# A change to a kernel

A Trainium2 kernel in Tile. Each change is traced through the code before it is run; then its result is given, and at the end why.

## The inputs

From the reference program:

~~~python
D_MODEL = 1024
BATCH = 1
SEQ = 256
DEPTH = 2
GRID_W = 64
CTX_LEN = 256
N_GROUPS = 4
GROUP_W = D_MODEL // 4
MIX_W = 4 * GROUP_W
SUB_W = GROUP_W // N_GROUPS
CHUNK = 128
POOL_WINDOWS = (2, 4, 8, 16)
MLA_HEADS = 4
QK_NOPE = 64
QK_ROPE = 32
V_HEAD = 64
QK_HEAD = QK_NOPE + QK_ROPE
Q_LORA = 3 * D_MODEL // 16
KV_LORA = D_MODEL // 8
ROPE_BASE = 10000.0
Q_BLOCK = 128
D_FF = 7 * D_MODEL // 2
N_EXPERTS = 8
TOP_K = 2
N_ADA = 6
EPS = 1e-6
N_DENSE = (DEPTH + 1) // 2
N_MOE = DEPTH // 2
OFF_A = 0
OFF_B = OFF_A + 2 * GROUP_W
OFF_CQ = OFF_B + GROUP_W
OFF_CKV = OFF_CQ + Q_LORA
OFF_CKR = OFF_CKV + KV_LORA
OFF_D = OFF_CKR + QK_ROPE
IN_W = OFF_D + GROUP_W
kernel_name = 'hybrid_parallel_groups_dit_block'
_drawn_inputs = setup_inputs
def setup_inputs(seed: int = 0) -> dict:
    key = jax.random.key(seed)
    ks = iter(jax.random.split(key, 40))
    def nrm(shape, scale):
        return jax.random.normal(next(ks), shape, jnp.float32) * scale
    def gain(shape, noise=0.02):
        return 1.0 + nrm(shape, noise)
    D = D_MODEL
    return {
        'x': nrm((BATCH, SEQ, D), 1.0),
        'c': nrm((BATCH, D), 1.0),
        'ctx': nrm((BATCH, CTX_LEN, D), 1.0),
        'c_ctx': nrm((D,), 1.0),
        'ada_w': nrm((DEPTH, D, N_ADA * D), 0.5 * D ** -0.5),
        'ada_b': nrm((DEPTH, N_ADA * D), 0.02),
        'norm1_g': gain((DEPTH, D)),
        'w_in': nrm((DEPTH, D, IN_W), D ** -0.5),
        'gmlp_norm_g': gain((DEPTH, GROUP_W)),
        'spatial_w': nrm((DEPTH, N_GROUPS, CHUNK, CHUNK), CHUNK ** -0.5),
        'spatial_b': gain((DEPTH, N_GROUPS, CHUNK)),
        'pool_w': nrm((DEPTH, N_GROUPS, SUB_W, SUB_W), SUB_W ** -0.5),
        'pool_scale': gain((DEPTH, GROUP_W), 0.1),
        'q_norm_g': gain((DEPTH, Q_LORA)),
        'w_uq': nrm((DEPTH, Q_LORA, MLA_HEADS * QK_HEAD), Q_LORA ** -0.5),
        'kv_norm_g': gain((DEPTH, KV_LORA)),
        'w_ukv': nrm((DEPTH, KV_LORA, MLA_HEADS * (QK_NOPE + V_HEAD)), KV_LORA ** -0.5),
        'qk_q_g': gain((DEPTH, QK_HEAD)),
        'qk_k_g': gain((DEPTH, QK_HEAD)),
        'fourier_w': nrm((DEPTH, GROUP_W, GROUP_W), GROUP_W ** -0.5),
        'w_out': nrm((DEPTH, MIX_W, D), MIX_W ** -0.5),
        'norm2_g': gain((DEPTH, D)),
        'ffn_w_gate': nrm((N_DENSE, D, D_FF), D ** -0.5),
        'ffn_w_up': nrm((N_DENSE, D, D_FF), D ** -0.5),
        'ffn_w_down': nrm((N_DENSE, D_FF, D), D_FF ** -0.5),
        'router_w': nrm((N_MOE, D, N_EXPERTS), D ** -0.5),
        'moe_w_gate': nrm((N_MOE, N_EXPERTS, D, D_FF), D ** -0.5),
        'moe_w_up': nrm((N_MOE, N_EXPERTS, D, D_FF), D ** -0.5),
        'moe_w_down': nrm((N_MOE, N_EXPERTS, D_FF, D), D_FF ** -0.5),
    }
def setup_inputs(seed=0):
    import zlib
    import numpy as np
    out = dict(_drawn_inputs(seed))
    spreads = {}
    factors = {'ctx': 5.045,
     'norm1_g': 4.306,
     'gmlp_norm_g': 8.0,
     'spatial_b': 8.0,
     'pool_scale': 2.672,
     'q_norm_g': 8.0,
     'kv_norm_g': 8.0,
     'qk_q_g': 8.0,
     'qk_k_g': 8.0,
     'norm2_g': 3.465}
    for name, (base, spread) in spreads.items():
        noise = np.random.default_rng([zlib.crc32(name.encode()), seed]).standard_normal(out[name].shape)
        drawn = base * np.exp(spread * noise) if base else spread * noise
        out[name] = jnp.asarray(drawn.astype(out[name].dtype))
    for name, factor in factors.items():
        out[name] = (out[name] * factor).astype(out[name].dtype)
    return out
~~~

## The kernel

This version passes the check below. Parts that the changes do not touch are left out, as marked.

~~~python
from contextlib import ExitStack
import numpy as np
import concourse.bass as bass
import concourse.bacc as bacc
import concourse.tile as tile
from concourse import mybir
from concourse.bass_utils import run_bass_kernel_spmd
F32 = mybir.dt.float32
F32R = mybir.dt.float32r
I32 = mybir.dt.int32
AF = mybir.ActivationFunctionType
ALU = mybir.AluOpType
AX = mybir.AxisListType
PSUM = bass.MemoryType.PSUM
D = 1024
T = 256
# ... lines 17 to 24 left out
for _n, _w in (("ident", 128), ("ones", 1), ("sel", 8), ("neghalf", 8), ("tri", 128), ("iota", 128), ("iota64", 128),
# ... lines 26 to 31 left out
for _n, _w in (("n1g", 8), ("n2g", 8), ("adab", 48), ("gmlp", 2), ("pscale", 2), ("qg", 2), ("kvg", 1)):
# ... lines 33 to 42 left out
def _consts():
# ... lines 44 to 46 left out
    put("ident", np.eye(128))
# ... lines 48 to 54 left out
    put("cs256", np.concatenate([np.cos(ang[:, 0::2]), np.sin(ang[:, 0::2]), np.cos(ang[:, 1::2]),
# ... lines 56 to 65 left out
    cosf = np.stack([cos, cos], axis=2).reshape(2, 128, 32)
    sinf = np.stack([-sin, sin], axis=2).reshape(2, 128, 32)
    put("cos", cosf.transpose(1, 0, 2).reshape(128, 64))
    put("sin", sinf.transpose(1, 0, 2).reshape(128, 64))
# ... lines 70 to 75 left out
    put("invc", ic.transpose(1, 0, 2).reshape(128, 512))
    e = np.arange(8)
    put("lt8", (e[None, :] < e[:, None]).astype(np.float32).reshape(1, 64))
    put("neghalf", -0.5)
    return c
def _pt(v):
    return v.reshape(-1, 128).T
def _layout(i):
    a = {}
    a["cst"] = _consts()
    a["cT"] = np.stack([_pt(i["c"][0]), _pt(i["c_ctx"])], axis=2).reshape(128, 16)
    tok = np.concatenate([i["x"][0], i["ctx"][0]], axis=0)
    a["xT"] = tok.reshape(2, 256, 8, 128).transpose(0, 3, 2, 1).reshape(2, 128, 2048)
    for l in range(2):
# ... lines 90 to 97 left out
        ps("adab", _pt(i["ada_b"][l]))
# ... lines 99 to 104 left out
        kv = i["w_ukv"][l].reshape(128, 4, 2, 64).transpose(0, 2, 1, 3).reshape(128, 512)
# ... lines 106 to 110 left out
        pb("ws", i["spatial_w"][l].transpose(2, 0, 1).reshape(128, 512))
        bs = np.repeat(i["spatial_b"][l].reshape(2, 2, 1, 128), 64, axis=2).reshape(2, 128, 128)
        pb("bs", bs.transpose(1, 0, 2).reshape(128, 256))
# ... lines 114 to 117 left out
        pb("wp", wp.reshape(128, 256))
        pb("wf", i["fourier_w"][l].reshape(2, 128, 256).transpose(1, 0, 2).reshape(128, 512))
        if l == 1:
            pb("rw", i["router_w"][0].reshape(8, 128, 8).transpose(1, 0, 2).reshape(128, 64))
# ... lines 122 to 126 left out
        cat = np.concatenate(cols, axis=1)
        wi = np.empty((5, 128, 2048), np.float32)
        cat = cat.reshape(8, 128, 5, 256)
        for u in range(5):
            c5 = cat[:, :, u]
            if u < 3:
                wi[u] = c5.reshape(8, 128, 2, 128).transpose(1, 2, 0, 3).reshape(128, 2048)
            else:
                wi[u] = c5.transpose(1, 0, 2).reshape(128, 2048)
        a[f"win{l}"] = wi
        a[f"wcq{l}"] = w[:, 768:896].reshape(8, 128, 128).transpose(1, 0, 2).reshape(128, 1024)
        w = i["w_out"][l]
        if l == 0:
            w = w.reshape(8, 128, 4, 2, 128).transpose(2, 1, 3, 0, 4)
# ... lines 141 to 147 stand in the diff
        o = np.empty((n, NCH, 3, 128, 2048), np.float32)
        if fm:
            for q, w in enumerate((g, u)):
                w = w.reshape(n, 8, 128, NCH, 2, 128).transpose(0, 3, 2, 4, 1, 5)
                o[:, :, q] = w.reshape(n, NCH, 128, 2048)
        else:
            w = np.stack([g, u]).reshape(2, n, 2, 4, 128, NCH, 256).transpose(1, 5, 2, 4, 3, 0, 6)
            o[:, :, :2] = w.reshape(n, NCH, 2, 128, 2048)
        o[:, :, 2] = d.reshape(n, NCH, 2, 128, 1024).transpose(0, 1, 3, 2, 4).reshape(n, NCH, 128, 2048)
        return o.reshape(n * NCH * 3, 128, 2048)
# ... lines 158 to 160 left out
def build(tc, I, out):
    nc = tc.nc
    V, S, G, PE = nc.vector, nc.scalar, nc.gpsimd, nc.tensor
# ... lines 164 to 168 left out
    per, per_close = pool("per", bufs=1, side="left")
    sm, sm_close = pool("sm", bufs=4, side="left")
    wps = []
    turns = {"raw": 0, "split": 0, "unit": 0}
    def weights(name, nraw, nw):
        wps.append((*pool(name, bufs=2, side="left"), nraw, nw))
# ... lines 175 to 184 left out
    def raw_unit(src, n=2048):
        turns["unit"] += 1
        i = turns["unit"] % (len(more) + sum(w[2] for w in wps))
        if i < len(more):
            r = more[i]()
            if isinstance(r, list):
                for k, h in enumerate(r):
                    nc.sync.dma_start(h, src[:, k * 1024:k * 1024 + 1024])
                return r
        else:
            wp, bufs = ring("raw")
            r = wp.tile([128, n], F32, tag="raw", bufs=bufs, name="raw")
        newest[:] = [nc.sync.dma_start(r, src).ins]
        return r
    def split(r):
        wp, bufs = ring("split")
        hi = wp.tile([128, 1024], F32R, tag="wh", bufs=bufs, name="wh")
        S.activation(hi, r, AF.Copy)
        lo = wp.tile([128, 1024], F32R, tag="wl", bufs=bufs, name="wl")
        V.tensor_tensor(out=lo, in0=r, in1=hi.bitcast(F32), op=ALU.subtract)
        return hi, lo
    def halves(src, n=2048):
        r = raw_unit(src, n)
        return [split(h) for h in (r if isinstance(r, list) else [r[:, a:a + 1024] for a in range(0, n, 1024)])]
    def mm3(o, wh, wl, rh, rl, start, stop, **kw):
        PE.matmul(o, wh, rh, start=start, stop=False, **kw)
        PE.matmul(o, wh, rl, start=False, stop=False, **kw)
        PE.matmul(o, wl, rh, start=False, stop=stop, **kw)
    def hilo(hi, lo, src):
        S.activation(hi, src, AF.Copy)
        V.tensor_tensor(out=lo, in0=src, in1=hi.bitcast(F32), op=ALU.subtract)
# ... lines 216 to 222 left out
    prb = [None, None]
    early = CST["tri"][0]
    nc.sync.dma_start(cT, I["cT"])
    nc.sync.dma_start(cst[:, :early], I["cst"][:, :early])
    nc.sync.dma_start(prs[0], I["prs0"])
    def load_prb(l):
        prb[l] = per.tile([128, NPRB], F32, tag="prb", name=f"prb{l}")
        nc.sync.dma_start(prb[l], I[f"prb{l}"])
    def ps_(l, n, a=0, w=1):
        return prs[l][:, PRS[n][0] + a:PRS[n][0] + a + w]
    def pb_(l, n):
        return prb[l][:, PRB[n][0]:PRB[n][1]]
    ident = C("ident")
    ones = C("ones")
    ada = [per.tile([128, 48, 2], F32, name=f"ada{l}") for l in range(2)]
    c32 = per.tile([128, 8, 32], F32, name="c32")
    V.memset(c32, 0.0)
    S.activation(c32[:, :, 0:2], cT, AF.Silu)
    def adav(l, j, kt, s):
        return ada[l][:, j * 8 + kt, s:s + 1]
# ... lines 243 to 245 left out
    def temps(name, **bufs):
        nonlocal tp_close, tq_close
        if tp_close is not None:
            tp_close()
            tq_close()
        tq, tq_close = pool(name + "q", bufs=1, side="right")
        tm, tp_close = pool(name, bufs=1, side="right")
        NB.update(bufs)
        tp.update({k: tq if k in ("t1", "t2") else tm for k in bufs})
    def t8(name, dt=F32R, shape=(128, 8, 256)):
        return a8.tile(list(shape), dt, tag="a8", name=name)
    def tt(tag, name, shape, dt=F32):
        return tp[tag].tile(list(shape), dt, tag=tag, bufs=NB[tag], name=name)
    def t4(name, shape=(128, 4, 256)):
        return tt("t4", name, shape)
    def t3(name):
        return tt("t3", name, (128, 2, 4, 96))
    def t2(name, shape=(128, 2, 256), dt=F32):
        return tt("t2", name, shape, dt)
    def t1(name, shape=(128, 256)):
        return tt("t1", name, shape)
    def ta(name, shape=(128, 256)):
        return tt("ta", name, shape)
# ... lines 269 to 306 stand in the diff
        n = len(ss)
        ps = PS()
        for kt in range(8):
            j = kt % 4
            for i, s in enumerate(ss):
                sq = t1("sq")
                S.activation(sq, xs[s][:, kt], AF.Square)
                PE.matmul(ps[32 * j:32 * j + 32, i * 256:i * 256 + 256], ones.to_broadcast([128, 32]), sq, start=kt < 4 and i == 0,
                          stop=kt >= 4 and i == n - 1, tile_position=(0, 32 * j), skip_group_check=True)
        sb = t2("ssb", (128, 512))
        S.activation(sb[:, :n * 256], ps[:, :n * 256], AF.Copy)
        pt = PS()
        for t in range(2 * n):
            PE.matmul(pt[:, t:t + 1], sb[:, t * 128:t * 128 + 128], C("sel", 0, 1), start=True, stop=True)
        r = rstd(pt[:, :2 * n], 2 * n, D)
        R = []
        for i in range(n):
            pr = PS()
            for t in range(2):
                PE.transpose(pr[:, t * 128:t * 128 + 128], r[:, 2 * i + t:2 * i + t + 1].to_broadcast([128, 128]), ident)
            R.append(tt("R", "R", (128, 256)))
            S.activation(R[i], pr[:, :256], AF.Copy)
# ... lines 329 to 335 stand in the diff
            t_ = t1("nm")
            V.scalar_tensor_tensor(t_, xs[s][:, kt], g[:, i:i + 1], R, op0=ALU.mult, op1=ALU.mult)
            sh = adav(l, jsh, kt, s)
            S.activation(hi[:, kt], t_, AF.Identity, bias=sh)
            if lo is not None:
                V.scalar_tensor_tensor(lo[:, kt], t_, sh, hi[:, kt].bitcast(F32), op0=ALU.add, op1=ALU.subtract)
    ALL = list(range(8))
    def fm(w, xhl, n=256, kts=range(8), ps=None):
        ps = PW() if ps is None else ps
        last = len(xhl) - 1
# ... lines 346 to 351 left out
    def tm(ws, xhl):
        pss = [PW() for _ in xhl]
# ... lines 354 to 365 left out
    def kv_in(l, st, ps_ckv, ps_g1, c0):
        st.ckvg = ta("ckvg")
        S.activation(st.ckvg, ps_ckv[:, c0:c0 + 256], AF.Copy, scale=ps_(l, "kvg"))
        sq = ta("ckvs")
        S.activation(sq, ps_ckv[:, c0:c0 + 256], AF.Square)
        st.g1 = ta("g1")
        V.tensor_copy(st.g1[64:96], ps_g1[64:96, c0:c0 + 256])
        ss = PS()
# ... lines 374 to 376 left out
        kp = PS()
        st.k = t3("k")
        for t in range(2):
            PE.transpose(kp[:, 32 * t:32 * t + 32], st.g1[64:96, t * 128:t * 128 + 128], ident[64:96, 64:96])
        for t in range(2):
            V.tensor_copy(st.k[:, t, :, 64:96], kp[:, None, 32 * t:32 * t + 32].to_broadcast([128, 4, 32]))
    def q_in1(l, st, ps_g1, c0):
        st.cq1s = ta("cq1s", (64, 256))
        S.activation(st.cq1s, ps_g1[:64, c0:c0 + 256], AF.Square)
        st.cq1g = ta("cq1g", (64, 256))
        V.tensor_scalar(st.cq1g, ps_g1[:64, c0:c0 + 256], ps_(l, "qg", 1)[:64], None, op0=ALU.mult)
    def q_in0(l, st, ps_cq, c0):
        sq = ta("cq0s")
        S.activation(sq, ps_cq[:, c0:c0 + 256], AF.Square)
        st.cq0g = ta("cq0g")
        S.activation(st.cq0g, ps_cq[:, c0:c0 + 256], AF.Copy, scale=ps_(l, "qg", 0))
        ss = PS()
# ... lines 394 to 397 left out
    def headnorm(z, g, rope):
        zf = z.rearrange("p t h d -> p (t h) d")
        sq = t3("hsq").rearrange("p t h d -> p (t h) d")
        S.activation(sq, zf, AF.Square)
        ss = sm.tile([128, 8], F32, tag="hss", name="hss")
        V.tensor_reduce(out=ss, in_=sq, axis=AX.X, op=ALU.add)
        r = rstd(ss, 8, 96)
        V.tensor_tensor(out=zf, in0=zf, in1=r[:, :, None].to_broadcast([128, 8, 96]), op=ALU.mult)
        V.tensor_tensor(out=zf, in0=zf, in1=g[:, None, :].to_broadcast([128, 8, 96]), op=ALU.mult)
        if rope:
            for t in range(2):
# ... lines 409 to 413 left out
                w = ta("rp", (128, 4, 32))
                w4 = w.rearrange("p h (a b f) -> p h a b f", a=2, b=2)
                for b in range(2):
                    V.tensor_tensor(out=w4[:, :, :, b, :], in0=z4[:, :, :, 1 - b, :],
                                    in1=s4[:, None, :, b, :].to_broadcast([128, 4, 2, 8]), op=ALU.mult)
                V.tensor_tensor(out=zr, in0=zr, in1=co[:, None, :].to_broadcast([128, 4, 32]), op=ALU.mult)
                V.tensor_tensor(out=zr, in0=zr, in1=w, op=ALU.add)
    def head_t(z, name, scale=1.0):
        dst = t4(name, (96, 4, 256))
        for h2 in range(2):
            ps = PS()
            pv = ps.rearrange("p (h t) -> p h t", h=2)
            for h in range(2):
                for t in range(2):
                    PE.transpose(pv[:96, h, t * 128:t * 128 + 128], z[:, t, 2 * h2 + h, :], ident)
            S.activation(dst[:, 2 * h2:2 * h2 + 2, :], pv[:96], AF.Copy, scale=scale)
        return dst
    def kv_up(l, st, rope):
        r, k = st.kr, st.k
        st.v = tt("v", "v", (128, 2, 256))
        for t in range(2):
            ps = PS()
            PE.matmul(ps, st.ckvg[:, t * 128:t * 128 + 128], pb_(l, "wukv"), start=True, stop=True)
            S.activation(k[:, t, :, :64], ps[:, :256].rearrange("p (h d) -> p h d", h=4), AF.Copy,
# ... lines 438 to 441 left out
    def q_up(l, st, rope):
        r = st.qr
        q = t3("q")
        for t in range(2):
            ps = PS()
            PE.matmul(ps[:, :384], st.cq0g[:, t * 128:t * 128 + 128], pb_(l, "wuq0"), start=True, stop=False)
            PE.matmul(ps[:, :384], st.cq1g[:, t * 128:t * 128 + 128], pb_(l, "wuq1")[:64], start=False, stop=True)
            S.activation(q[:, t].rearrange("p h d -> p (h d)"), ps[:, :384], AF.Copy, scale=r[:, t:t + 1])
        headnorm(q, pb_(l, "gq"), rope)
        st.qT = head_t(q, "qT", SCALE)
    def attend(st, keys):
        nk = 2 * len(keys)
        pts = {}
        def soft(h, t):
            sc = PSC()
# ... lines 457 to 463 stand in the diff
            V.reciprocal(m[:, 2:3], m[:, 1:2])
            V.tensor_scalar(p[:, :nk * 128], p[:, :nk * 128], m[:, 2:3], None, op0=ALU.mult)
            tr = PTR()
            for k in range(nk):
                PE.transpose(tr[:, k * 128:k * 128 + 128], p[:, k * 128:k * 128 + 128], ident)
            pts[h] = tb("pt", (128, 4, 128))
            S.activation(pts[h][:, :nk], tr.rearrange("p (k q) -> p k q", k=4)[:, :nk], AF.Copy)
        def soft2(pr, t):
            sc = PSC()
# ... lines 473 to 479 stand in the diff
            for j in range(2):
                a = slice(j * 256, j * 256 + 256)
                S.activation(p[:, a], sc[:, a], AF.Exp, bias=m[:, j:j + 1], accum_out=m[:, 2 + j:3 + j])
            V.reciprocal(m[:, 4:6], m[:, 2:4])
            p2 = p.rearrange("p (j k) -> p j k", j=2)
            V.tensor_tensor(out=p2, in0=p2, in1=m[:, 4:6, None].to_broadcast([128, 2, 256]), op=ALU.mult)
            tr = PTR()
            for k in range(4):
                PE.transpose(tr[:, k * 128:k * 128 + 128], p[:, k * 128:k * 128 + 128], ident)
            pt = tb("pt", (128, 4, 128))
            S.activation(pt.rearrange("p k q -> p (k q)"), tr, AF.Copy)
# ... lines 491 to 503 left out
        for pr in range(2):
            for t in range(2):
                if nk == 2:
                    steps.append(lambda pr=pr, t=t: (soft2(pr, t), mix(pr, t)))
                    continue
                steps.append(lambda pr=pr, t=t: soft(2 * pr, t))
                steps.append(lambda pr=pr, t=t: (soft(2 * pr + 1, t), mix(pr, t)))
# ... lines 511 to 527 left out
    def gate_mix(l, st):
        ss = sm.tile([128, 2], F32, tag="vss", name="vss")
        for t in range(2):
            S.activation(t1("vsq"), st.va[:, t], AF.Square, accum_out=ss[:, t:t + 1])
# ... lines 532 to 536 left out
        for b in range(2):
            ps = PS()
# ... lines 539 to 543 left out
            y = t1("ya", (128, 2, 128))
            V.scalar_tensor_tensor(y, ps[:, :256].rearrange("p (t c) -> p t c", t=2), ps_(l, "gmlp", b),
                                   bs[:, b, None, :].to_broadcast([128, 2, 128]), op0=ALU.mult, op1=ALU.add)
# ... lines 547 to 549 left out
    def pool_mix(l, st):
        z = st.z
        inv = C("invc").rearrange("p (b t) -> p b t", b=2)
        s2 = t2("s2", (128, 2, 272))
        s4 = t2("s4", (128, 2, 272))
        s8 = s2[:, 1]
        V.tensor_tensor(out=s2[:, :, 1:272], in0=z[:, :, 0:271], in1=z[:, :, 1:272], op=ALU.add)
        V.tensor_tensor(out=s4[:, :, 2:271], in0=s2[:, :, 1:270], in1=s2[:, :, 3:272], op=ALU.add)
        d = t2("df")
        V.tensor_tensor(out=d[:64, 0], in0=s2[:64, 0, 8:264], in1=inv[:64, 0], op=ALU.mult)
        V.tensor_tensor(out=d[64:, 0], in0=s4[64:, 0, 8:264], in1=inv[64:, 0], op=ALU.mult)
        V.tensor_tensor(out=s8[:, 4:269], in0=s4[:, 1, 2:267], in1=s4[:, 1, 6:271], op=ALU.add)
        V.tensor_tensor(out=d[64:, 1], in0=s8[64:, 4:260], in1=s8[64:, 12:268], op=ALU.add)
        V.tensor_tensor(out=d[64:, 1], in0=d[64:, 1], in1=inv[64:, 1], op=ALU.mult)
        V.tensor_tensor(out=d[:64, 1], in0=s8[:64, 8:264], in1=inv[:64, 1], op=ALU.mult)
        V.tensor_tensor(out=d, in0=d, in1=z[:, :, 8:264], op=ALU.subtract)
        wpl = pb_(l, "wp").rearrange("p (b d) -> p b d", b=2)
        for b in range(2):
            ps = PS()
            PE.matmul(ps[:, :256], wpl[:, b, :], d[:, b], start=True, stop=True)
            sc = ps_(l, "pscale", b)
            S.activation(st.mh[:, 2 + b], ps[:, :256], AF.Copy, scale=sc)
            V.scalar_tensor_tensor(st.ml[:, 2 + b], ps[:, :256], sc, st.mh[:, 2 + b].bitcast(F32), op0=ALU.mult,
                                   op1=ALU.subtract)
    def fourier_in(st, pz):
        zd = st.zd = t2("zd")
        z0 = t1("z0")
        S.activation(z0, pz[:, :256], AF.Copy)
        V.tensor_tensor(out=zd[:, 0], in0=z0, in1=pz[:, 256:], op=ALU.add)
        V.tensor_tensor(out=zd[:, 1], in0=z0, in1=pz[:, 256:], op=ALU.subtract)
    def fourier_mix(l, st):
        cs = C("cs256").rearrange("p (t f) -> p t f", t=2)
        y = t2("fy")
        for b in range(2):
            ps = PS()
            for t in range(2):
                PE.matmul(ps[:, t * 256:t * 256 + 256], st.zd[:, t, b * 128:b * 128 + 128], cs[:, t, :], start=True, stop=True)
            a = t2("fa", (128, 2, 128, 2))
            S.activation(a, ps.rearrange("p (r c j) -> p c j r", r=2, c=2), AF.Copy)
            p2 = PS()
# ... lines 590 to 593 left out
        for b in range(2):
            ps = PS()
# ... lines 596 to 598 left out
    def wout(l, s, st):
        def step(u):
            for m, w in enumerate(halves(I[f"wout{l}"][u])):
                d = 2 * u + m
                ps = PW()
# ... lines 604 to 607 left out
                V.scalar_tensor_tensor(x, ps[:, :256], adav(l, 2, d, s), x, op0=ALU.mult, op1=ALU.add)
        return [lambda u=u: step(u) for u in range(4)]
    KORD = [6, 7, 0, 1, 2, 3, 4, 5]
    def u_out(st, b, ps, c0):
        if b == 0:
            st.u = t2("u")
        S.activation(st.u[:, b], ps[:, c0:c0 + 256], AF.Gelu_apprx_tanh)
    def v_out(st, ps):
        st.va = t2("va")
        S.activation(st.va.rearrange("p t f -> p (t f)"), ps, AF.Gelu_apprx_tanh)
    def z_out(st, b, ps, c0):
        if b == 0:
            st.z = t2("z", (128, 2, 272))
            V.memset(st.z[:, :, 0:8], 0.0)
            V.memset(st.z[:, :, 264:272], 0.0)
        V.tensor_copy(st.z[:, b, 8:264], ps[:, c0:c0 + 256])
# ... lines 624 to 630 stand in the diff
    pq, pq_close = pool("pq0", bufs=1, space=PSUM)
    PB = lambda: pb.tile([128, 512], F32, tag="b", name="b")
    turn = [0]
    def PS():
        turn[0] += 1
        return PB() if turn[0] % 5 > 2 else pq.tile([128, 512], F32, tag="b0", bufs=3, name="b0")
    PSC = PTR = lambda: PS()
    PW = lambda: pq.tile([128, 512], F32, tag="w", bufs=3, name="w")
    x_, c_ = St(), St()
    for s in (0, 1):
        nc.sync.dma_start(xs[s], I["xT"][s])
    big = lambda: [t8("adaw", F32, (128, 2048))]
    adaw[0] = ada0_load(0, big())
    adaw[4] = ada0_load(4, big())
    rw0 = t8("rw0", F32, (128, 2048))
    nc.sync.dma_start(rw0, I["win0"][0])
    adaw[1] = ada0_load(1, [t4("adaw", (128, 1024)) for _ in range(2)])
    for u in (5, 2, 6):
        adaw[u] = ada0_load(u)
    adaw[3] = ada0_load(3, [t2("adaw", (128, 512)) for _ in range(4)])
    adaw[7] = ada0_load(7, [tt(k, "adaw", (128, 512)) for k in ("v", "v", "tb", "tb")])
    R = stats(0, 1)
    ada0_unit(0)
    ada0_unit(4)
    xhl = [(t8("xh0"), t8("xl0")), (t8("xh1"), t8("xl1"))]
    for a in range(4):
        if a:
            with tc.high_priority():
                ada0_unit(a)
                ada0_unit(4 + a)
        for s in (1, 0):
            modulate(0, "n1g", 0, 1, s, R[s], [2 * a, 2 * a + 1], *xhl[s])
        if a == 0:
            ws = [split(rw0[:, 0:1024]), split(rw0[:, 1024:2048])]
            pckv, pg1 = PW(), PW()
        fm(ws[0], xhl, kts=[2 * a, 2 * a + 1], ps=pckv)
        fm(ws[1], xhl, kts=[2 * a, 2 * a + 1], ps=pg1)
    nc.sync.dma_start(cst[:, early:], I["cst"][:, early:])
    load_prb(0)
    def w0_u():
        for b, w in enumerate(halves(I["win0"][1])):
# ... lines 672 to 674 left out
    def w0_v():
        pv = tm(halves(I["win0"][3]), xhl)
        v_out(x_, pv[0])
        v_out(c_, pv[1])
    def w0_z():
        pz = [fm(w, xhl) for w in halves(I["win0"][2])]
# ... lines 681 to 683 left out
    def w0_d():
        pd = tm(halves(I["win0"][4]), xhl)
        fourier_in(x_, pd[0])
        fourier_in(c_, pd[1])
    kv_in(0, c_, pckv, pg1, 256)
    kv_in(0, x_, pckv, pg1, 0)
    kv_up(0, c_, False)
    for st, c0 in ((x_, 0), (c_, 256)):
        q_in1(0, st, pg1, c0)
    pcq = fm(halves(I["wcq0"], 1024)[0], xhl)
    kv_up(0, x_, True)
# ... lines 695 to 703 stand in the diff
    new_mix(c_)
    w_ = wout(0, 0, x_)
    merge([lambda: fourier_mix(0, c_), w_[0], lambda: gate_mix(0, c_)] + w_[1:] + [lambda: pool_mix(0, c_)],
          attend(c_, [c_]))
    fhl = (t8("fh"), t8("fl"))
    modulate(0, "n2g", 3, 4, 0, stats(0), ALL, *fhl)
    for f in wout(0, 1, c_):
# ... lines 711 to 716 stand in the diff
        r = rx.tile([128, 2048], F32, tag="rx", bufs=1, name="rx")
        nc.sync.dma_start(r, src)
        return r
    nc.sync.dma_start(prs[1], I["prs1"])
# ... lines 721 to 745 stand in the diff
        def down(c, hh, hl):
            for m, wd in enumerate(halves(I["ffn"][3 * c + 2])):
                for d in range(8):
                    a = slice(d * 128, d * 128 + 128)
                    o = acc[d // 2][:, (d % 2) * 256:(d % 2) * 256 + 256]
                    last = c == NCH - 1 and m == 1
                    first = c == 0 and m == 0 and d % 2 == 0
                    mm3(o, wd[0][:, a], wd[1][:, a], hh[m], hl[m], first, last and d % 2 == 1,
                        skip_group_check=True)
        prev = None
        for c in range(NCH):
            for f in extra.get(c, []):
                f()
            rg = raw_unit(I["ffn"][3 * c])
            ru = raw_unit(I["ffn"][3 * c + 1])
            hh, hl = [], []
            for m in range(2):
# ... lines 763 to 771 left out
                hh.append(fp.tile([128, 256], F32R, tag="hh", bufs=3, name="hh"))
                hl.append(fp.tile([128, 256], F32R, tag="hl", bufs=3, name="hl"))
                hilo(hh[m], hl[m], g)
            if c:
                down(c - 1, *prev)
            prev = (hh, hl)
        down(NCH - 1, *prev)
        for d in range(8):
            x = xs[s][:, d]
            V.scalar_tensor_tensor(x, acc[d // 2][:, (d % 2) * 256:(d % 2) * 256 + 256], adav(0, 5, d, s), x,
                                   op0=ALU.mult, op1=ALU.add)
    fc = []
    def norm2_c():
        fc.extend((t8("fh"), t8("fl")))
        modulate(0, "n2g", 3, 4, 1, stats(1), ALL, *fc)
    ex0 = {c: [] for c in range(NCH)}
# ... lines 788 to 794 stand in the diff
    load_prb(1)
    x1, c1 = St(), St()
    xhl = []
    def l1_norm():
        xhl.append((t8("xh"), t8("xl")))
        modulate(1, "n1g", 0, 1, 0, stats(0), ALL, *xhl[0])
    def l1_kv():
        new_mix(x1)
        ws = halves(I["win1"][0])
        pckv, pg1 = fm(ws[0], xhl), fm(ws[1], xhl)
# ... lines 805 to 807 left out
    def l1_q():
        pcq = fm(halves(I["wcq1"], 1024)[0], xhl)
        q_in0(1, x1, pcq, 0)
        q_up(1, x1, True)
    def l1_f():
        fourier_in(x1, tm(halves(I["win1"][4]), xhl)[0])
        fourier_mix(1, x1)
    def l1_u():
        for b, w in enumerate(halves(I["win1"][1])):
            u_out(x1, b, fm(w, xhl), 0)
    def l1_v():
        v_out(x1, tm(halves(I["win1"][3]), xhl)[0])
        gate_mix(1, x1)
    def l1_z():
        for b, w in enumerate(halves(I["win1"][2])):
# ... lines 823 to 825 left out
    for c, f in ((0, l1_norm), (3, l1_kv), (4, l1_q)):
        ex1[c].append(f)
    for u in range(8, 24):
        ex1[u - 10 if u > 11 else u - 8].append(lambda u=u: ada1_unit(u))
# ... lines 830 to 835 left out
    TB = lambda name, shape: te.tile(list(shape), F32, tag="tb", name=name)
# ... lines 837 to 840 left out
    def PS():
        turn[0] += 1
        return PSC() if turn[0] % 2 else PTR()
    chain = PS
# ... lines 845 to 849 left out
    PW = fill
    def filler(f):
        def run():
            nonlocal PS
            PS = fill
            f()
            PS = chain
        return run
    chl = [tuple(t8(n, F32R, (128, 8, 258)) for n in ("xh", "xl"))]
    ch, cl = chl[0]
    gc = sm.tile([128, 8], F32, tag="gc", bufs=1, name="gc")
    V.scalar_tensor_tensor(gc, ada[1][:, 8:16, 1], 1.0, ps_(1, "n1g", 0, 8), op0=ALU.add, op1=ALU.mult)
    hilo(ch[:, :, 256:258], cl[:, :, 256:258], ada[1][:, 0:8, 1:2].to_broadcast([128, 8, 2]))
    for kt in range(8):
        g = gc[:, kt:kt + 1]
        S.activation(ch[:, kt, :256], xs[1][:, kt], AF.Copy, scale=g)
# ... lines 866 to 869 left out
    ws = halves(I["win1"][0])
    PW = chain
    pg1, pckv = fm(ws[1], chl, 258), fm(ws[0], chl, 258)
    PW = fill
    cc = [t1("cc") for _ in range(2)]
    for b, (ps, a, z) in enumerate(((pckv, 0, 128), (pg1, 64, 96))):
        V.tensor_tensor(out=cc[b][a:z], in0=ps[a:z, :256], in1=Rc[a:z], op=ALU.mult)
        V.tensor_scalar(cc[b][a:z], cc[b][a:z], ps[a:z, 256:257], None, op0=ALU.add)
# ... lines 878 to 883 left out
    def wout1(u, m, kt):
        if not wacc:
            wacc.extend(pq.tile([128, 512], F32, tag=f"acc{i}", name=f"acc{i}") for i in range(4))
        if m == 0:
            wraw[u] = raw_unit(I["wout1"][u])
# ... lines 889 to 893 left out
    def masks(gm, slots, numbers="iota"):
# ... lines 895 to 898 left out
    g2 = sm.tile([128, 8], F32, tag="g2", bufs=1, name="g2")
    V.scalar_tensor_tensor(g2, ada[1][:, 32:40, 0], 1.0, ps_(1, "n2g", 0, 8), op0=ALU.add, op1=ALU.mult)
    rw = pb_(1, "rw").rearrange("p (k e) -> p k e", k=8)
    V.tensor_tensor(out=c32[:, :, 0:8], in0=rw, in1=g2[:, :, None].to_broadcast([128, 8, 8]), op=ALU.mult)
    ps = fill()
    for kt in range(8):
        PE.matmul(ps[:, 0:8], adav(1, 3, kt, 0).to_broadcast([128, 128]), rw[:, kt], start=kt == 0, stop=kt == 7)
    shl = sm.tile([128, 8], F32, tag="shl", bufs=1, name="shl")
    V.tensor_copy(shl, ps[:, 0:8])
    spares = [t8("spare", F32, (128, 2048)) for _ in range(NPRE)]
# ... lines 909 to 912 left out
    for i in range(NPRE + 1):
        first[i] = old() if i == 2 else spares[i - (i > 2)]
        nc.sync.dma_start(first[i], I["moe"][i])
# ... lines 916 to 919 left out
    PW = PS
# ... lines 921 to 924 left out
    hT = t8("hT", F32)
    NHT = 4
    ps = PS()
    for d in range(8):
        x = xs[0][:, d]
        xlast = V.scalar_tensor_tensor(x, wacc[d // 2][:, (d % 2) * 256:(d % 2) * 256 + 256], adav(1, 2, d, 0), x,
                                       op0=ALU.mult, op1=ALU.add).ins
        sq = t1("sq")
# ... lines 933 to 937 left out
        PE.matmul(o[:, :256], ones.to_broadcast([128, 32]), sq, start=d < 4, stop=False, tile_position=(0, 32 * j),
                  skip_group_check=True)
        PE.matmul(o[:, 256:], c32[:, d, :], x, start=False, stop=d >= 4, tile_position=(0, 32 * j),
                  skip_group_check=True)
    sb = t2("ssb", (128, 512))
    sbi = S.activation(sb, ps, AF.Copy).ins
    ps = PS()
    for t in range(2):
        PE.matmul(ps[:, t:t + 1], sb[:, t * 128:t * 128 + 128], C("sel", 0, 1), start=True, stop=True)
    R = rstd(ps[:, :2], 2, D)
    pt = PS()
    for t in range(2):
        PE.matmul(pt[:, t * 8:8 + t * 8], sb[:, 256 + t * 128:384 + t * 128], C("sel"), start=True, stop=True)
    with tc.issue_after(sbi):
        for d in range(NHT, 8):
            S.activation(hT[:, d], xs[0][:, d], AF.Copy, scale=g2[:, d:d + 1])
    rt = sm.tile([128, 2, 16], F32, bufs=1, name="rt")
    L = sm.tile([128, 2, 8], F32, tag="L", bufs=1, name="L")
    for t in range(2):
        V.scalar_tensor_tensor(L[:, t], pt[:, t * 8:8 + t * 8], R[:, t:t + 1], shl, op0=ALU.mult, op1=ALU.add)
    la = L[:, :, None, :].to_broadcast([128, 2, 8, 8])
    lb = L[:, :, :, None].to_broadcast([128, 2, 8, 8])
    gt = t1("gt", (128, 2, 8, 8))
    eq = t1("eq", (128, 2, 8, 8))
    V.tensor_tensor(out=gt, in0=la, in1=lb, op=ALU.is_gt)
    V.tensor_tensor(out=eq, in0=la, in1=lb, op=ALU.is_equal)
    lt8 = C("lt8").rearrange("p (e j) -> p e j", e=8)
    V.tensor_tensor(out=eq, in0=eq, in1=lt8[:, None].to_broadcast([128, 2, 8, 8]), op=ALU.mult)
    V.tensor_tensor(out=gt, in0=gt, in1=eq, op=ALU.add)
    gate, slot = rt[:, :, 0:8], rt[:, :, 8:16]
    sel = sm.tile([128, 2, 8], F32, tag="sel", bufs=1, name="sel")
    selr = sm.tile([128, 2, 8], F32, tag="selr", bufs=1, name="selr")
    V.tensor_reduce(out=sel, in_=gt, axis=AX.X, op=ALU.add)
    V.tensor_scalar(selr, sel, 1.5, None, op0=ALU.is_lt)
    pp = PS()
    PE.matmul(pp[:, 0:16], C("tri"), selr.rearrange("p t e -> p (t e)"), start=True, stop=False)
    PE.matmul(pp[:, 8:16], ones.to_broadcast([128, 128]), selr[:, 0], start=False, stop=True)
    V.tensor_scalar(slot, selr, -1e4, 1e4, op0=ALU.mult, op1=ALU.add)
    V.tensor_tensor(out=slot, in0=slot, in1=pp[:, :16].rearrange("p (t e) -> p t e", t=2), op=ALU.add)
    gm0 = t2("gm", (128, 2, 1, 128))
    last_mask = masks(gm0, [[slot[:, t, 0:1] for t in range(2)]])
    ht = t8("ht", F32, (128, 2, 1024))
    for t in range(2):
        for k4 in range(2):
            ps = fill()
            for k in range(4):
                PE.transpose(ps[:, k * 128:k * 128 + 128], hT[:, k4 * 4 + k, t * 128:t * 128 + 128], ident)
            a = slice(k4 * 512, k4 * 512 + 512)
            if k4:
                V.tensor_scalar(ht[:, t, a], ps, R[:, t:t + 1], None, op0=ALU.mult)
            else:
                S.activation(ht[:, t, a], ps, AF.Copy, scale=R[:, t:t + 1])
    NR = NE - 1
    cap = sm.tile([128, 8], F32, tag="cap", bufs=1, name="cap")
    slr = sm.tile([128, 4, NR], F32, tag="slr", bufs=1, name="slr")
    cnti = sm.tile([128, 2], I32, tag="cnti", bufs=1, name="cnti")
    ordi = sm.tile([128, NR], I32, tag="ordi", bufs=1, name="ordi")
    with tc.issue_after(last_mask):
        mxl = sm.tile([128, 2, 4], F32, tag="mxl", bufs=1, name="mxl")
        V.tensor_reduce(out=mxl[:, :, 0], in_=L, axis=AX.X, op=ALU.max)
        V.tensor_tensor(out=L, in0=L, in1=mxl[:, :, 0:1].to_broadcast([128, 2, 8]), op=ALU.subtract)
        S.activation(gate, L, AF.Exp)
        V.tensor_tensor(out=gate, in0=gate, in1=selr, op=ALU.mult)
        V.tensor_reduce(out=mxl[:, :, 1], in_=gate, axis=AX.X, op=ALU.add)
        V.reciprocal(mxl[:, :, 2], mxl[:, :, 1])
        V.tensor_tensor(out=gate, in0=gate, in1=mxl[:, :, 2:3].to_broadcast([128, 2, 8]), op=ALU.mult)
        cnt = sm.tile([128, 8], F32, tag="cnt", bufs=1, name="cnt")
        pp = PS()
        for t in range(2):
            PE.matmul(pp[:, 0:8], ones.to_broadcast([128, 128]), selr[:, t], start=t == 0, stop=t == 1)
        V.tensor_copy(cnt, pp[:, 0:8])
        r3 = [128, NR, NR]
        ca = cnt[:, None, 1:8].to_broadcast(r3)
        cb = cnt[:, 1:8, None].to_broadcast(r3)
        rg = t1("rg", tuple(r3))
        re_ = t1("rq", tuple(r3))
        V.tensor_tensor(out=rg, in0=ca, in1=cb, op=ALU.is_gt)
        V.tensor_tensor(out=re_, in0=ca, in1=cb, op=ALU.is_equal)
        V.tensor_tensor(out=re_, in0=re_, in1=lt8[:, 1:8, 1:8], op=ALU.mult)
        V.tensor_tensor(out=rg, in0=rg, in1=re_, op=ALU.add)
        rk = sm.tile([128, NR], F32, tag="rk", bufs=1, name="rk")
        V.tensor_reduce(out=rk, in_=rg, axis=AX.X, op=ALU.add)
        pm = t1("pm", tuple(r3))
        V.tensor_tensor(out=pm, in0=rk[:, None, :].to_broadcast(r3), in1=C("iota", 0, NR)[:, :, None].to_broadcast(r3),
                        op=ALU.is_equal)
        V.tensor_tensor(out=rg, in0=pm, in1=C("iota", 1, 8)[:, None, :].to_broadcast(r3), op=ALU.mult)
        V.tensor_reduce(out=rk, in_=rg, axis=AX.X, op=ALU.add)
        V.tensor_copy(ordi, rk)
        r4 = [128, 4, NR, NR]
        pg = t1("pg", tuple(r4))
        V.tensor_tensor(out=pg, in0=rt.rearrange("p t (a e) -> p (t a) e", a=2)[:, :, None, 1:8].to_broadcast(r4),
                        in1=pm[:, None].to_broadcast(r4), op=ALU.mult)
        V.tensor_reduce(out=slr, in_=pg, axis=AX.X, op=ALU.add)
        V.memset(cap[:, 0:1], 128.0)
        V.tensor_scalar(cap[:, 1:8], pm[:, 0], 64.0, 64.0, op0=ALU.mult, op1=ALU.add)
        V.tensor_tensor(out=cnt, in0=cnt, in1=cap, op=ALU.subtract)
        cmx = sm.tile([128, 2], F32, tag="cmx", bufs=1, name="cmx")
        V.tensor_reduce(out=cmx[:, 0:1], in_=cnt, axis=AX.X, op=ALU.max)
        V.tensor_scalar(cnti[:, 0:1], cmx[:, 0:1], 512.0, None, op0=ALU.add)
# ... lines 1037 to 1040 left out
    def PS():
        turn[0] += 1
        return pq.tile([128, 512], F32, tag="tr", bufs=2, name="b") if turn[0] % 2 else pq.tile([128, 512], F32, tag="b", name="b")
    def slots_of(st, gm, gates):
        st.gT = gp.tile([128, 256], F32R, tag="gT", name="gT")
        st.g = sm.tile([128, 1], F32, tag="sg", bufs=8, name="sg")
        ps = PS()
        for t in range(2):
            PE.transpose(ps[:, t * 128:t * 128 + 128], gm[t], ident)
        for t in range(2):
            PE.matmul(ps[:, 256:257], gm[t], gates[t], start=t == 0, stop=t == 1)
        S.activation(st.gT, ps[:, :256], AF.Copy)
# ... lines 1053 to 1057 left out
    def prep_full(slots, gates, gm=None):
        st = St()
        if gm is None:
            gm = t2("gm", (128, 2, 1, 128))
            masks(gm, [slots])
        gm = [gm[:, t, 0] for t in range(2)]
        e = t8("ef", F32R, (128, 2, 8, 128))
        for k4 in range(2):
            ps = PS()
            gather(gm, range(4 * k4, 4 * k4 + 4), ps, 128)
            for k in range(4):
                kt = 4 * k4 + k
                sh = adav(1, 3, kt, 0)
                S.activation(e[:, 0, kt], ps[:, k * 128:k * 128 + 128], AF.Identity, bias=sh)
                V.scalar_tensor_tensor(e[:, 1, kt], ps[:, k * 128:k * 128 + 128], sh, e[:, 0, kt].bitcast(F32), op0=ALU.add,
# ... lines 1073 to 1076 left out
    def prep_small(ranks):
        n = len(ranks)
        gm = t8("gms", F32, (128, 2, n, 128))
        masks(gm, [[slr[:, 2 * t + 1, r:r + 1] for t in range(2)] for r in ranks], "iota64")
        es = t8("es", F32, (128, 8, n, 64))
        for kt in range(8):
            ps = PS()
# ... lines 1084 to 1088 left out
        for i, r in enumerate(ranks):
# ... lines 1090 to 1092 left out
            sts.append(st)
# ... lines 1094 to 1096 left out
    def unit_at(e, u):
        if isinstance(e, int):
            return I["moe"][e * NCH * 3 + u]
        return I["moe"][bass.ds(e * (NCH * 3) + u, 1)].rearrange("a p f -> p (a f)")
    def split_unit(e, u):
        if isinstance(e, int) and e == 0 and u in first:
            r = first[u]
            ws = []
            for a in (0, 1024):
                nsplit[0] += 1
                with ExitStack() as st:
# ... lines 1108 to 1110 left out
                    ws.append(split(r[:, a:a + 1024]))
            return ws
        return halves(unit_at(e, u))
    def full(st, e):
        yd = []
        def down(c, g):
# ... lines 1117 to 1119 left out
            for m in range(2):
                PE.transpose(pt[:, m * 128:m * 128 + 128], g[:, m * 128:m * 128 + 128], ident)
            hhl = t2("hhl", (128, 2, 256), F32R)
# ... lines 1123 to 1130 left out
        def chunk(c):
# ... lines 1132 to 1139 left out
            g = t1("sg")
# ... lines 1141 to 1144 left out
            prev.append(g)
            if c == NCH - 1:
                down(c, prev.pop())
                st.y = t8("y", F32R, (128, 2, 1024))
                for q in range(2):
                    a = slice(q * 512, q * 512 + 512)
                    S.activation(st.y[:, 0, a], yd[q], AF.Copy, scale=st.g)
# ... lines 1152 to 1155 left out
    def add_to(d, ps):
        x = xs[0][:, d]
        V.scalar_tensor_tensor(x, ps, adav(1, 5, d, 0), x, op0=ALU.mult, op1=ALU.add)
    def scatter_full(st):
        for d2 in range(4):
            ps = PS()
# ... lines 1162 to 1168 left out
    def small(st, e, last=False):
        yd = []
        def down(c, g):
            if not yd:
                yd.append(pq.tile([128, 512], F32, tag="ys", name="ys"))
            pt = pq.tile([128, 512], F32, tag="tr", bufs=2, name="tr")
            for m in range(2):
                PE.transpose(pt[:, m * 64:m * 64 + 64], g[64:, m * 128:m * 128 + 128], ident[64:, 64:])
            h = t1("hs", (128, 128))
            V.tensor_copy(h, pt[:, :128])
            r = raw_unit(unit_at(e, c * 3 + 2))
            rs = r if isinstance(r, list) else [r[:, 0:1024], r[:, 1024:2048]]
# ... lines 1181 to 1185 left out
        def chunk(c):
            ps = pq.tile([128, 512], F32, tag="gu", bufs=2, name="gu")
            for hf in range(2):
                r = raw_unit(unit_at(e, c * 3 + hf))
                rs = r if isinstance(r, list) else [r[:, 0:1024], r[:, 1024:2048]]
# ... lines 1191 to 1278 left out
def kernel(**inputs):
# ... lines 1280 to 1282 left out
    I = {}
    for k, a in arrays.items():
        I[k] = nc.dram_tensor(f"in_{k}", a.shape, F32, kind="ExternalInput").ap()
# ... lines 1286 to 1291 left out
~~~

## The check

Each version is built for the chip and then run in the instruction-level simulator with its race detector on. The run must end, and the outputs must be finite and agree with the reference within bounds. A version can fail by a data race, a semaphore race, a deadlock, NaN or inf, wrong values, a read of memory that it has not written, or a refusal by the build. The simulator fills memory that was never written with NaN and refuses most reads of bytes that still belong to an earlier tile. Tile gives a tile its slot at its first write; tiles of one tag take their slots in the order in which the code first writes them, while other ready work may be reordered; a deadlock over slots is found when the kernel is built.

## Change 1, to the kernel above

~~~diff
--- before.py
+++ after.py
@@ -141,7 +141,9 @@
         else:
             w = w.reshape(4, 2, 128, 1024)[[3, 0, 1, 2]].transpose(0, 2, 1, 3)
         a[f"wout{l}"] = w.reshape(4, 128, 2048)
-    a["ada0"] = i["ada_w"][0].reshape(8, 128, 24, 256).transpose(2, 1, 0, 3).reshape(24, 128, 2048)
+    a["ada0"] = np.concatenate(
+        [i["ada_w"][0][:, :2048].reshape(8, 128, 8, 256).transpose(2, 1, 0, 3).reshape(8, 128, 2048),
+         i["ada_w"][0][:, 2048:].T.reshape(16, 2, 128, 1024).transpose(0, 2, 1, 3).reshape(16, 128, 2048)])
     a["ada1"] = i["ada_w"][1].T.reshape(24, 2, 128, 1024).transpose(0, 2, 1, 3).reshape(24, 128, 2048)
     def units(g, u, d, fm):
         n = g.shape[0]
@@ -269,38 +271,43 @@
     def tb(name, shape=(128, 512)):
         return TB(name, shape)
     adaw = {}
-    aw = None
     def ada0_load(u, tiles=None):
         if tiles is None:
-            if u < 20:
-                tiles = [raw_unit(I["ada0"][u])] if u < 8 or u % 2 else [aw]
-            else:
-                tiles = [ada_raw(I["ada0"][u])]
-            load = u > 7 and u < 20 and u % 2 == 0
+            tiles = [raw_unit(I["ada0"][u])]
         else:
-            load = True
-        n = 2048 // len(tiles)
-        if load:
+            n = 2048 // len(tiles)
             for i, t in enumerate(tiles):
                 nc.sync.dma_start(t, I["ada0"][u][:, i * n:i * n + n])
+        n = 2048 // len(tiles)
         return [t[:, a:a + 256] for t in tiles for a in range(0, n, 256)]
     def ada0_unit(u):
-        r = adaw[u] if u in adaw else ada0_load(u)
-        ps = PS() if u < 8 else PW()
+        r = adaw[u]
+        ps = PS()
         for kt in range(8):
             j = kt % 4
             PE.matmul(ps[32 * j:32 * j + 32, :256], c32[:, kt, :], r[kt],
                       start=kt < 4, stop=kt >= 4, tile_position=(0, 32 * j))
-        sb = (ta if u < 8 else t1)("adasb")
+        sb = ta("adasb")
         S.activation(sb, ps[:, :256], AF.Copy)
         for m in range(2):
             PE.matmul(ps[:, 256 + 2 * m:258 + 2 * m], sb[:, m * 128:m * 128 + 128], C("sel", 0, 2), start=True, stop=True)
         V.tensor_tensor(out=ada[0][:, 2 * u:2 * u + 2, :], in0=ps[:, 256:260].rearrange("p (m i) -> p m i", m=2),
                         in1=ps_(0, "adab", 2 * u, 2)[:, :, None].to_broadcast([128, 2, 2]), op=ALU.add)
+    JUNK = ["jk"]
+    def ada_cols(l, u, src, n):
+        r = src.rearrange("p (m k) -> p m k", m=2)
+        e = V if l == 0 else V
+        for m in range(2):
+            for i in range(n):
+                j = r[:, m] if i == n - 1 else tt(JUNK[0], "junk", (128, 1024))
+                e.scalar_tensor_tensor(j, r[:, m], 1.0, cb[0][:, i], op0=ALU.mult, op1=ALU.mult,
+                                       accum_out=ada[l][:, 2 * u + m, i:i + 1])
+        a = ada[l][:, 2 * u:2 * u + 2, :n]
+        e.tensor_tensor(out=a, in0=a, in1=ps_(l, "adab", 2 * u, 2)[:, :, None].to_broadcast([128, 2, n]), op=ALU.add)
     def rstd(ss, n, dim):
         ms = sm.tile([128, 8], F32, tag="ms", name="ms")
         V.tensor_scalar(ms[:, :n], ss, 1.0 / dim, EPS, op0=ALU.mult, op1=ALU.add)
-        r = sm.tile([128, 8], F32, tag="rs", bufs=12, name="rs")
+        r = sm.tile([128, 8], F32, tag="rs", bufs=8, name="rs")
         G.tensor_tensor(out=r[:, :n], in0=ms[:, :n], in1=C("neghalf", 0, n), op=ALU.pow)
         return r
     def stats(*ss):
@@ -329,7 +336,7 @@
         return R if n > 1 else R[0]
     def modulate(l, n, jsh, jsc, s, R, kts, hi, lo=None):
         a, w = kts[0], len(kts)
-        g = sm.tile([128, 8], F32, tag="gs", bufs=6, name="gs")
+        g = sm.tile([128, 8], F32, tag="gs", bufs=4, name="gs")
         V.scalar_tensor_tensor(g[:, :w], ada[l][:, jsc * 8 + a:jsc * 8 + a + w, s], 1.0, ps_(l, n, a, w), op0=ALU.add,
                                op1=ALU.mult)
         for i, kt in enumerate(kts):
@@ -457,7 +464,7 @@
             for i, ks in enumerate(keys):
                 PE.matmul(sc[:, i * 256:i * 256 + 256], st.qT[:, h, t * 128:t * 128 + 128], ks.kT[:, h, :],
                           start=True, stop=True)
-            m = sm.tile([128, 6], F32, tag="mx", bufs=6, name="mx")
+            m = sm.tile([128, 6], F32, tag="mx", bufs=4, name="mx")
             V.tensor_reduce(out=m[:, 0:1], in_=sc[:, :nk * 128], axis=AX.X, op=ALU.max, negate=True)
             p = tb("p")
             S.activation(p[:, :nk * 128], sc[:, :nk * 128], AF.Exp, bias=m[:, 0:1], accum_out=m[:, 1:2])
@@ -473,7 +480,7 @@
             for j in range(2):
                 PE.matmul(sc[:, j * 256:j * 256 + 256], st.qT[:, 2 * pr + j, t * 128:t * 128 + 128],
                           keys[0].kT[:, 2 * pr + j, :], start=True, stop=True)
-            m = sm.tile([128, 6], F32, tag="mx", bufs=6, name="mx")
+            m = sm.tile([128, 6], F32, tag="mx", bufs=4, name="mx")
             V.tensor_reduce(out=m[:, 0:2], in_=sc.rearrange("p (j k) -> p j k", j=2), axis=AX.X, op=ALU.max,
                             negate=True)
             p = tb("p")
@@ -624,7 +631,7 @@
     def new_mix(st):
         st.mh, st.ml = t8("mh"), t8("ml")
     NPRE = 3
-    temps("tp0", t4=3, t3=3, t2=8, t1=4, ta=6, tb=3, v=2, R=2)
+    temps("tp0", jk=1, t4=3, t3=3, t2=8, t1=3, ta=6, tb=3, v=2, R=2)
     TB = lambda name, shape: tt("tb", name, shape)
     weights("w0", 3, 3)
     pb, pb_close = pool("pb", bufs=2, space=PSUM)
@@ -695,9 +702,19 @@
     q_in0(0, x_, pcq, 0)
     q_in0(0, c_, pcq, 256)
     q_up(0, x_, True)
-    aw = t8("aw", F32, (128, 2048))
+    cb = []
+    def cast_c():
+        cb[:] = [t8("cb", F32, (128, 2, 1024))]
+        for i in range(2):
+            for k4 in range(2):
+                ps = PS()
+                for k in range(4):
+                    PE.transpose(ps[:, k * 128:k * 128 + 128],
+                                 c32[:, k4 * 4 + k, i:i + 1].to_broadcast([128, 128]), ident)
+                S.activation(cb[0][:, i, k4 * 512:k4 * 512 + 512], ps, AF.Copy)
+    cast_c()
     new_mix(x_)
-    ada0s = lambda *us: lambda: [ada0_unit(u) for u in us]
+    ada0s = lambda *us: lambda: [ada_cols(0, u, raw_unit(I["ada0"][u]), 2) for u in us]
     merge(pri(1000, attend(x_, [x_, c_])),
           [ada0s(8, 9), w0_v, w0_u, ada0s(10, 11), lambda: gate_mix(0, x_), w0_z, w0_d, lambda: fourier_mix(0, x_),
            ada0s(12, 13), ada0s(16, 17, 18, 19), lambda: q_up(0, c_, False), ada0s(14, 15), lambda: pool_mix(0, x_)])
@@ -711,6 +728,7 @@
         f()
     PS = PB
     pq_close()
+    JUNK[0] = "t4"
     temps("tp1", t4=3, t3=2, t2=6, t1=3, ta=5, v=2, R=1)
     rx, rx_close = pool("rx", bufs=1, side="left")
     def ada_raw(src):
@@ -721,25 +739,8 @@
     pq, pq_close = pool("pq1", bufs=1, space=PSUM)
     PW = lambda: pq.tile([128, 512], F32, tag="gu", bufs=2, name="gu")
     fp, fp_close = pool("fp", bufs=2, side="right")
-    cb = t8("cb", F32, (128, 2, 1024))
-    def cast_c():
-        for i in range(2):
-            for k4 in range(2):
-                ps = PS()
-                for k in range(4):
-                    PE.transpose(ps[:, k * 128:k * 128 + 128],
-                                 c32[:, k4 * 4 + k, i:i + 1].to_broadcast([128, 128]), ident)
-                S.activation(cb[:, i, k4 * 512:k4 * 512 + 512], ps, AF.Copy)
     def ada1_unit(u):
-        r = (raw_unit if u > 14 else ada_raw)(I["ada1"][u]).rearrange("p (m k) -> p m k", m=2)
-        n = 2 if u < 8 else 1
-        for m in range(2):
-            for i in range(n):
-                j = r[:, m] if n == 1 else t4("junk", (128, 1024))
-                V.scalar_tensor_tensor(j, r[:, m], 1.0, cb[:, i], op0=ALU.mult, op1=ALU.mult,
-                                       accum_out=ada[1][:, 2 * u + m, i:i + 1])
-        a = ada[1][:, 2 * u:2 * u + 2, :n]
-        V.tensor_tensor(out=a, in0=a, in1=ps_(1, "adab", 2 * u, 2)[:, :, None].to_broadcast([128, 2, n]), op=ALU.add)
+        ada_cols(1, u, (raw_unit if u > 14 else ada_raw)(I["ada1"][u]), 2 if u < 8 else 1)
     def ffn(s, fhl, extra):
         fh, fl = fhl
         acc = [pq.tile([128, 512], F32, tag=f"acc{i}", name=f"acc{i}") for i in range(4)]
@@ -788,7 +789,7 @@
     ex0[1] += pri(100, [norm2_c])
     ex0[0].append(cast_c)
     for u in range(4):
-        ex0[3 + u].append(lambda u=u: ada0_unit(20 + u))
+        ex0[3 + u].append(lambda u=u: ada_cols(0, 20 + u, ada_raw(I["ada0"][20 + u]), 2))
     for u in range(8):
         ex0[3 + u].append(lambda u=u: ada1_unit(u))
     ffn(0, fhl, ex0)
~~~

### Trace

1. The hunks in order.
- H1 (`a["ada0"]`): units 0-7 keep the k-major layout; units 8-23 become transposed columns, `[16, 128, 2048]`.
- H2: `ada0_load` loses `aw` and the u>7 branches; `ada0_unit` uses only `PS()` and `ta`; new `JUNK`, new `ada_cols` (reads `cb[0]`, writes `ada[l]` by `accum_out`, junk from tag `jk` or `t4`); tag `rs` bufs 12→8.
- H3: tag `gs` 6→4.
- H4, H5: tag `mx` 6→4 in `soft` and `soft2`.
- H6: `temps("tp0")` gains `jk=1`; `t1` 4→3.
- H7: `aw` (tag `a8`) goes; `cast_c` moves up and runs once, taking an `a8` slot and four `PS()` turns; units 8-19 go through `ada_cols` with `raw_unit`.
- H8: `JUNK[0] = "t4"`.
- H9: the later `cb = t8(...)` and `cast_c` go; `ada1_unit` calls `ada_cols`.
- H10: units 20-23 go through `ada_cols` with `ada_raw`.

2. H1 layout. `[:, :2048]` is 1024×2048; the reshape (kt, p, u, c) to (u, p, kt, c) equals the old units 0-7. `[:, 2048:].T` is 4096×1024; index (u', m, p, k) is column 2048 + 256u' + 128m + p. With u = u'+8 that is column 128(2u+m) + p, which `ada[0][p, 2u+m]` must hold. Unit 8, m=0: block 16, column 2048+p. Unit 15, m=1: block 31, column 3968+p. Unit 23, m=1: block 47, column 6016+p, the last of 48. The indices agree.

3. Who writes `cb[0]` before the first read? `cast_c()` is called ahead of the `merge`. Each transpose takes `c32[:, k4*4+k, i]` broadcast over 128 columns, so `ps[p, k*128+q] = c32[q, 4*k4+k, i]`. The copy lands at `cb[p, i, k4*512 + k*128 + q]`, which is silu(c_i) at feature 128·kt+q, matching the k axis of `r`. Four copies (i 0-1, k4 0-1) cover all 2×1024 columns. `c32[:, :, 0:2]` is written by the `AF.Silu` activation at the start and overwritten only in layer 1 (`out=c32[:, :, 0:8]`), after both casts. Each `ps` is one 512-column bank, written by TensorE and read by ScalarE; both may touch PSUM.

4. `ada_cols`, n=2, unit 8. m=0, i=0: `i == n - 1` is false, so the product goes to junk and the sum to `ada[0][:, 16, 0]`. i=1: the product overwrites `r[:, 0]` in place and the sum goes to `ada[0][:, 16, 1]`. Does the in-place write spoil a later read? `r[:, 0]` has no later reader, since m=1 works on `r[:, 1]`, and the i=0 read is ordered before it by Tile's dependency on the same tile. Output and input are the same range, not a partial overlap. For n=1 (ada1 units 8-23), i=0 is the last trip and runs in place. Both tensor inputs are SBUF fp32 starting at partition 0, so the hang that the Trainium skill's "VectorE: DVE Perf Modes" describes for inputs in different quadrants has no opening. The closing add reads `ada[l][:, 2u:2u+2, :n]`, all four (or two) elements of which were just written by the accumulator.

5. Can `raw_unit` hand back a list, on which `src.rearrange` would break? Only when `i < len(more)`. The lines filling `more` are left out. The printed `ada1_unit` of the old code called `.rearrange` on a `raw_unit` result later than this point, and `ada0_load` wrapped it in a list as a single tile, so both depend on `more` being empty up to then. Turn counts shift: units 8, 10, …, 18 add six `raw_unit` calls. Each raw tile's readers are the four VectorE instructions right after it.

6. Is each `ada[0]` column written before it is read? The order of units in the `merge` list is unchanged. `wout(0, 0, x_)` reads j=2, blocks 16-23, units 8-11. `modulate(0, "n2g", 3, 4, ...)` reads blocks 24-39, units 12-19. Both follow that `merge`. The FFN epilogue reads j=5, blocks 40-47, units 20-23, issued at c=3..6 before the epilogue. `ada0_unit` is now called only for u 0-7, all present in `adaw`.

7. Junk tags. In phase tp0 `jk` is a key of `temps`, so `tp["jk"]` and `NB["jk"]=1` exist; successive junk tiles are write-only and chain on VectorE. `JUNK[0] = "t4"` is set before `temps("tp1", t4=3, ...)`, and no `ada_cols` call lies between the two lines, so the stale `tp["jk"]` is never used. A `(128, 1024)` fp32 junk equals the 4 KiB `t4` slot.

8. The `a8` ring. `cb` takes the position `aw` held, same 8 KiB, last read by unit 15 in the same `merge`, where `aw` was last used by unit 14: equal pressure. The second `cb` is now taken inside `cast_c` at `ex0[0]`, chunk 0 of `ffn(0, ...)`. Before, it was taken just ahead of `ffn`; no printed `t8` call lies between, and `norm2_c` runs at chunk 1. `cb[:] = [...]` rebinds the list, so readers from c=3 on see the new tile. It must stay live through the `ex1` units, as the old `cb` did.

9. Space. `jk` adds 4096 B. `t1` loses one slot: the largest printed shape is 256 fp32 (`pg` is 4·7·7 = 196), 1024 B. `rs` loses 4×32 B, `gs` 2×32 B, `mx` 2×32 B at most, about 256 B. Net growth in phase tp0 is about 2816 B per partition. The pool sizes for `per` and `a8` are left out, so the total cannot be formed.

10. Reduced rings. `gs`: each `g` is read only inside its own `modulate`, so 4 slots suffice. `mx`: each `m` dies within its `soft`. `t1` in tp0: `sq`, `nm`, `vsq`, `ya`, `z0` each have one life of a few instructions; `adasb` no longer uses the tag, and at most one or two are live. `rs` is the long-lived one. Allocation order: stats (1), c_.kr (2), x_.kr (3), headnorm k of c_ (4), headnorm k of x_ (5), x_.qr (6), c_.qr (7), headnorm q of x_ (8), gate_mix x_ (9), headnorm q of c_ (10). Entries 2, 3, 6, 7, 9 come from left-out lines; 2, 3, 6 and 7 are inferred from `st.kr`, `st.qr`. c_.qr is read in `q_up(0, c_, False)` just before 10; only 8 and 9 are taken meanwhile, so three slots of eight are needed. Later phases hold `st.qr`, `Rc`'s source and `R` across no further `rs` allocation.

11. Removed work. `ada0_unit` for u≥8 took `PW()` banks and TensorE/ScalarE steps; without them tags `w` and `gu` see fewer users, and nothing else waited on those tiles. Four extra `PS()` turns shift the `b`/`b0` alternation, each tile short-lived. The sums move from fp32 matmul to fp32 VectorE accumulation over 1024 terms.

12. Weighing. No fault follows from the printed lines. The riskiest new access is the in-place `j = r[:, m]` for n=2, closed by `if i == n - 1`, which makes it the last use of that half. The open risks rank as SBUF space (about 2.8 KiB more, total unknown), then a slot deadlock from the tighter rings and the added VectorE load. The version is expected to pass.

Verdict before the run: it passes the check (chance of passing: 80 in 100).

### Result

The version passed the check.

## Why change 1 passed

A near version deadlocked:

~~~text
DeadlockException: Deadlock detected!
Tile prb1_5249 (needed by I-5250, InstDMACopy from kernel.py::232) is waiting for a slot of tag 'prb' of pool 'per' (bufs=1); all of that tag's slots are held by prb0_500.
Tile raw_1068 (needed by I-1069, InstDMACopy from kernel.py::199) is waiting for a slot of tag 'raw' (without tag= or offset=, a tile's tag is its name) of pool 'w0' (bufs=3); all of that tag's slots are held by raw_1059, raw_788, raw_797.
Tile junk_790 (needed by I-791, InstTensorScalarPtr from kernel.py::302) is waiting for a slot of tag 't4' of pool 'tp0' (bufs=3); all of that tag's slots are held by kT_559, kT_664, qT_732.
[cut]
~~~

From that version to this one (the hunks that bear on the fault; 6 others are left out):

~~~diff
--- before.py
+++ after.py
@@ -294,4 +294,5 @@
         V.tensor_tensor(out=ada[0][:, 2 * u:2 * u + 2, :], in0=ps[:, 256:260].rearrange("p (m i) -> p m i", m=2),
                         in1=ps_(0, "adab", 2 * u, 2)[:, :, None].to_broadcast([128, 2, 2]), op=ALU.add)
+    JUNK = ["jk"]
     def ada_cols(l, u, src, n):
         r = src.rearrange("p (m k) -> p m k", m=2)
@@ -299,6 +300,6 @@
         for m in range(2):
             for i in range(n):
-                j = r[:, m] if i == n - 1 else t4("junk", (128, 1024))
-                e.scalar_tensor_tensor(j, r[:, m], 1.0, cb[:, i], op0=ALU.mult, op1=ALU.mult,
+                j = r[:, m] if i == n - 1 else tt(JUNK[0], "junk", (128, 1024))
+                e.scalar_tensor_tensor(j, r[:, m], 1.0, cb[0][:, i], op0=ALU.mult, op1=ALU.mult,
                                        accum_out=ada[l][:, 2 * u + m, i:i + 1])
         a = ada[l][:, 2 * u:2 * u + 2, :n]
@@ -631,5 +632,5 @@
         st.mh, st.ml = t8("mh"), t8("ml")
     NPRE = 3
-    temps("tp0", t4=3, t3=3, t2=8, t1=4, ta=6, tb=3, v=2, R=2)
+    temps("tp0", jk=1, t4=3, t3=3, t2=8, t1=3, ta=6, tb=3, v=2, R=2)
     TB = lambda name, shape: tt("tb", name, shape)
     weights("w0", 3, 3)
@@ -724,4 +729,5 @@
     PS = PB
     pq_close()
+    JUNK[0] = "t4"
     temps("tp1", t4=3, t3=2, t2=6, t1=3, ta=5, v=2, R=1)
     rx, rx_close = pool("rx", bufs=1, side="left")
~~~

The weakest place is the slot for the throw-away product in `ada_cols`. The rule comes from the check and the message: a tile gets a slot at its first write and waits while all slots of its tag are held.

The near version wrote `t4("junk", (128, 1024))` in pool `tp0`, where `t4=3`. `head_t` also draws from `t4`, so `kT_559`, `kT_664` and `qT_732` held all three slots, and `attend(x_, [x_, c_])` reads all three until it ends. `junk_790` (I-791) therefore waited. `raw_788` and `raw_797`, likely units 8 and 9, kept two `raw` slots, `raw_1059` held the third, and `raw_1068` waited. The cycle likely closes through tiles that later attention steps take in tag order behind the stalled filler work; the message is cut and `merge` is left out.

This version writes `tt(JUNK[0], "junk", (128, 1024))` with `JUNK = ["jk"]` and `jk=1`. Only junk tiles use that tag and nothing reads them, so each waits only for the previous VectorE write.

After `JUNK[0] = "t4"` the junk uses `t4` again, as the kernel before the change did. There `temps("tp1", ...)` has opened fresh pools, and junk is taken only in `ex0` (n=2), before `l1_kv` and `l1_q` run in `ex1`. On the chip: not run.

The trace in hindsight. The cause was reached only in part. Step 7 saw that `jk` is a separate, write-only tag, which decides the pass, but it never counted the holders of `t4` in either phase. Step 12 called the in-place write the riskiest new access and put a slot deadlock, from the tighter rings, behind SBUF space; the risk the near run shows is junk against three held `t4` slots.

Step 8 is false in "Before, it was taken just ahead of `ffn`": a slot is given at the first write, which was already inside `cast_c` at `ex0[0]`.

Steps 5 (`more`), 9 (pool totals) and 10 (the `rs` order) rested on left-out lines. The result settles, for the build and simulator, that the extra 2816 B fit and that the slots form no cycle.

To carry over. When work that takes a scratch tile moves into another phase, count the long-lived tiles that hold that tag's slots there against `bufs`. If they fill it and are released only by interleaved work that itself waits for the moved code, through a held slot or tag order, expect a slot deadlock.
